# A change to a kernel

A Trainium2 kernel in Tile. Each change is traced through the code before it is run; then its result is given, and at the end why.

## The inputs

From the reference program:

~~~python
D_MODEL = 1024
BATCH = 1
SEQ = 128
DEPTH = 2
DEC_BATCH = 1
DEC_SEQ = 512
PAST_LEN = 128
GRID_W = 64
ROPE_BASE = 10000.0
EPS = 1e-6
NEG_INF = -1e30
Q_BLOCK = 128
N_BRANCH = 4
BRANCH_W = 256
A_HEADS = 4
A_KV_HEADS = 2
A_GROUP = A_HEADS // A_KV_HEADS
A_HD = 64
A_WINDOW = 128
A_SCALE = A_HD ** -0.5
B_HEADS = 4
B_Q_RANK = 192
B_KV_RANK = 128
B_NOPE = 64
B_ROPE = 32
B_VD = 64
B_SCALE = (B_NOPE + B_ROPE) ** -0.5
C_GROUPS = 4
C_GW = 64
C_WINDOWS = (2, 4, 8, 16)
D_HEADS = 4
D_DK = 64
D_DV = 64
D_CONV = 5
D_CHUNK = 64
FF_RAW = -(-8 * D_MODEL // 3)
D_FF = -(-FF_RAW // 256) * 256
IN_SIZES = (A_HEADS * A_HD, A_KV_HEADS * A_HD, A_KV_HEADS * A_HD,
            B_Q_RANK, B_KV_RANK, B_ROPE,
            C_GROUPS * C_GW,
            D_HEADS * (2 * D_DK + D_DV), D_HEADS * D_DV, 2 * D_HEADS, 2 * D_HEADS,
            N_BRANCH * D_MODEL)
P_IN = sum(IN_SIZES)
kernel_name = 'hybrid_prefix_diffusion_step'
~~~

The reference program's inputs, by name, type and shape:

~~~text
x_prompt: float32 [1, 128, 1024]
x_sample: float32 [1, 512, 1024]
cache_a_k: float32 [1, 2, 128, 2, 64]
cache_a_v: float32 [1, 2, 128, 2, 64]
cache_b_ckv: float32 [1, 2, 128, 128]
cache_b_krope: float32 [1, 2, 128, 32]
state_d_fwd: float32 [1, 2, 4, 64, 64]
state_d_bwd: float32 [1, 2, 4, 64, 64]
c: float32 [1, 1024]
c_ctx: float32 [1024]
w_mod: float32 [2, 1024, 6144]
b_mod: float32 [2, 6144]
g_pre1: float32 [2, 1024]
g_post1: float32 [2, 1024]
g_pre2: float32 [2, 1024]
g_post2: float32 [2, 1024]
w_in: float32 [2, 1024, 6256]
a_sink: float32 [2, 4]
b_g_cq: float32 [2, 192]
b_g_ckv: float32 [2, 128]
b_w_uq: float32 [2, 192, 384]
b_w_ukv: float32 [2, 128, 512]
c_w_pool: float32 [2, 4, 64, 64]
c_scale: float32 [2, 256]
d_conv: float32 [2, 5, 768]
d_a_log: float32 [2, 2, 4]
d_dt_bias: float32 [2, 2, 4]
d_g_norm: float32 [2, 64]
w_br: float32 [2, 4, 256, 1024]
w_o: float32 [2, 1024, 1024]
w_up: float32 [2, 1024, 5632]
w_down: float32 [2, 2816, 1024]
~~~

## The kernel

This version passes the check below. Parts that the changes do not touch are left out, as marked.

~~~python
from functools import partial
from itertools import chain
import numpy as np
import concourse.bass as bass
import concourse.tile as tile
from concourse import mybir
F32 = mybir.dt.float32
F32R = mybir.dt.float32r
I32 = mybir.dt.int32
AF = mybir.ActivationFunctionType
ALU = mybir.AluOpType
AX = mybir.AxisListType
PSUM = mybir.MemoryType.PSUM if hasattr(mybir, "MemoryType") else bass.MemoryType.PSUM
D = 1024
KT = 8
NS = 512
NTOK = 640
NT = 5
DEPTH = 2
HV = ((0, 384), (384, 256))
D_FF = 2816
FT = D_FF // 128
FGROUPS = ((0, 8), (8, 15), (15, 22))
BQ, BKV = 192, 128
EPS = 1e-6
A_SC = 64 ** -0.5
B_SC = 96 ** -0.5
C_AQ, C_AK, C_TM, C_CIN, C_QKV, C_Z, C_AB, C_GATE = 0, 256, 384, 864, 1120, 1888, 2144, 2160
NEG = -1e30
BLK = 32
MSTR = 129 * 128
SLOT = 1280
TG = 648
PRI_B, PRI_D = 700, 600
BG = 4
CONV_POOL = ()
O_ID, O_LE, O_GE = 0, 128, 256
O_LVL = 384
O_ONE = O_LVL + 128
CW = O_ONE + 128
O_GT, O_LT = CW, CW + 128
O_AM = CW + 256
CALL = O_AM + 256
# ... lines 44 to 46 left out
RS_F = RS_S0 ** 2, RS_S1 ** 2
RS_SEED = 1597463007.0 - 2.0 ** 31 + float(np.log2(-RS_S0)) * 2.0 ** 23
def host_constants():
# ... lines 50 to 65 left out
    for dim, o in ((64, 0), (32, 2)):
        nf = dim // 4
# ... lines 68 to 72 left out
        if dim == 64:
            rope[:, 0], rope[:, 1] = np.tile(cs, (2, 1)), np.tile(sn, (2, 1))
# ... lines 75 to 77 left out
    for gi, w in enumerate((2, 4, 8, 16)):
        for T, o in ((NS, 0), (128, NS)):
# ... lines 80 to 83 left out
def bc(ap, axis, n):
    a = ap.unsqueeze(axis)
    shape = list(a.shape)
    shape[axis] = n
    return a.to_broadcast(shape)
class Step:
    def __init__(self, nc, tc, pools, I, O):
        self.nc, self.tc, self.I, self.O = nc, tc, I, O
        self.sb, self.psp, self.dr = pools
        self.n = 0
        self.late = []
        self.dma = nc.sync
        self.bg = None
    def name(self, s):
        self.n += 1
        return f"{s}_{self.n}"
    BUFS = dict(raw=2, whi=3, wlo=3, acc=4, tg=2, cv=2, oh=4, X=2, T=2, U=4, V=2, P=4, dt=2, st=4)
    PSB = dict(g=3, s=2, c=1, t=1, o=1)
    def t(self, tag, shape, dt=F32, bufs=None):
        n = self.name(tag)
        return self.sb.tile(list(shape), dt, name=n, tag=tag, bufs=bufs or self.BUFS.get(tag, 1))
    def ps(self, tag):
        return self.psp.tile([128, 512], F32, name=self.name("ps" + tag), tag="ps" + tag, bufs=self.PSB[tag])
    def mm(self, out, lhsT, rhs, start=True, stop=True):
        return self.nc.tensor.matmul(out, lhsT, rhs, start=start, stop=stop, skip_group_check=True)
    def tr(self, out, in_):
        k = in_.shape[0]
        base = in_.base_partition() if hasattr(in_, "base_partition") else 0
        return self.nc.tensor.transpose(out, in_, self.ident[base:base + k, base:base + k])
    def wchunk(self, parts, a, b, tags=("whi", "wlo")):
        nc = self.nc
        raw = self.t("raw", [128, 1024])
        rv = raw[:, :a * b].rearrange("p (a b) -> p a b", b=b)
        for sl, src, *pp in parts:
            self.dma.dma_start(rv[pp[0] if pp else slice(0, 128), :, sl], src)
        hi, lo = (self.t(t, [128, 1024 if t[0] == "w" else SLOT], F32R)[:, :a * b] for t in tags)
        nc.scalar.activation(hi, raw[:, :a * b], AF.Copy)
        nc.vector.tensor_tensor(lo, raw[:, :a * b], hi, op=ALU.subtract)
        return hi.rearrange("p (a b) -> p a b", b=b), lo.rearrange("p (a b) -> p a b", b=b)
    def wchunk1(self, src):
        nc = self.nc
        raw = self.t("raw", [128, 1024])[:, :512]
        self.dma.dma_start(raw, src.rearrange("p k c -> p (k c)"))
        w = self.t("oh", [128, SLOT], F32R)[:, :1024].rearrange("p (a c) -> p a c", a=2)
        nc.scalar.activation(w[:, 0, :], raw, AF.Copy)
        nc.vector.tensor_tensor(w[:, 1, :], raw, w[:, 0, :], op=ALU.subtract)
        return w[:, 0:1, :], w[:, 1:2, :]
    def split(self, hi, lo, src, scale=None):
        nc = self.nc
        if scale is None:
            nc.scalar.activation(hi, src, AF.Copy)
            nc.vector.tensor_tensor(lo, src, hi, op=ALU.subtract)
        else:
            nc.scalar.activation(hi, src, AF.Copy, scale=scale)
            nc.vector.scalar_tensor_tensor(lo, src, scale, hi, op0=ALU.mult, op1=ALU.subtract)
    def fm(self, outs, w, h, nk, halves=(0, 1)):
        (whi, wlo), (hhi, hlo) = w, h
        for hf in halves:
            out, (o, sz) = outs[hf], HV[hf]
            for k in range(nk):
                for y, (wt, ht) in enumerate(((whi, hhi), (whi, hlo), (wlo, hhi))):
                    self.mm(out, wt(k), ht(k)[:, o:o + sz], k == 0 and y == 0, k == nk - 1 and y == 2)
    def fm_h(self, wch, hh, bank="g", outs=None, halves=(0, 1)):
        whi, wlo = wch
        if outs is None:
            outs = [self.ps(bank)[:, :n] for _, n in HV]
        self.fm(outs, (lambda k: whi[:, k, :], lambda k: wlo[:, k, :]),
                (lambda k: hh[0][:, k, :], lambda k: hh[1][:, k, :]), KT, halves)
        return outs
    def tmm(self, out, w, kws, hs, khs, tok, first, last):
        whi, wlo = w
        hhi, hlo = hs
        n = len(kws)
        ins = []
        for x, (kw, kh) in enumerate(zip(kws, khs)):
            a, b = hhi(kh)[:, tok * 128:tok * 128 + 128], hlo(kh)[:, tok * 128:tok * 128 + 128]
            for y, (l, r) in enumerate(((a, whi[:, kw, :]), (a, wlo[:, kw, :]), (b, whi[:, kw, :]))):
                ins.append(self.mm(out, l, r, first and x == 0 and y == 0, last and x == n - 1 and y == 2))
        return ins[0], ins[-1]
    def follow(self, ins, prev):
        self.tc.add_manual_dep(ins.ins, prev.ins.name,
                               mybir.DependencyInfo(mybir.DependencyClass.Sync, mybir.DependencyReason.DATA),
                               reason="order")
    def after(self, ins, prev):
        if prev is not None:
            self.tc.add_manual_dep(ins.ins, prev.ins.name,
                                   mybir.DependencyInfo(mybir.DependencyClass.NoSync, mybir.DependencyReason.SCHED_ONLY),
                                   reason="order")
    def keep(self, fns):
        prev = None
        for f in fns:
            ins = f()
            self.after(ins, prev)
            prev = ins
    def rsqrt(self, dst, ss, scale, eps=EPS):
        nc = self.nc
        sh = list(dst.shape)
# ... lines 181 to 183 left out
        def square():
            if sh[1:] == [1]:
                nc.vector.tensor_scalar(u, y, y, v, op0=ALU.mult, op1=ALU.mult)
            else:
                nc.vector.tensor_tensor(u, y, y, op=ALU.mult)
                nc.vector.tensor_tensor(u, u, v, op=ALU.mult)
# ... lines 190 to 197 left out
        nc, I = self.nc, self.I
# ... lines 199 to 204 left out
        raw = self.t("cs_raw", [128, 2, KT])
# ... lines 206 to 208 left out
        nc.scalar.activation(th, raw, AF.Tanh, scale=0.5)
        nc.vector.scalar_tensor_tensor(th, th, 1.0, raw, op0=ALU.add, op1=ALU.mult)
        nc.vector.tensor_scalar(self.cs[:, :, 0:2].rearrange("p k s -> p s k"), th, 0.5, None, op0=ALU.mult)
    def mod_begin(self, l):
        I = self.I
        M = dict(l=l, ga=self.dr.tile([2, 2, 1024], F32, name=self.name("ga")))
        M["gp"] = self.t("gp", [128, 2, KT], bufs=2)
        for w, n in enumerate(("g_pre1", "g_pre2")):
            self.dma.dma_start(M["gp"][:, w, :], I[n][l].rearrange("(k p) -> p k", p=128))
        M["A"] = self.t("modA", [128, 2, 2, KT], bufs=2)
        M["B"] = self.t("modB", [128, 2, 2, KT], bufs=2)
        return M
    def mod_bias(self, l, g):
        row = self.t("cv", [128, TG])[:, :512]
        for j in range(4):
            self.dma.dma_start(row[32 * j:32 * j + 32, :],
                               self.I["b_mod"][l, g * 2048 + j * 512:g * 2048 + j * 512 + 512].partition_broadcast(32))
        return row
    def mod_group(self, M, g, bank, tr_tag):
        nc, I, l = self.nc, self.I, M["l"]
        pb = self.ps(bank)
        def load(n):
            raw = self.t("V", [128, SLOT])[:, :1024].rearrange("p (j c) -> p j c", j=4)
            k, o = n % KT * 128, n // KT * 256
            self.dma.dma_start(raw, I["w_mod"][l, k:k + 128, g * 2048:g * 2048 + 2048]
                               .rearrange("p (j c) -> p j c", j=4)[:, :, o:o + 256])
            return raw
# ... lines 236 to 244 left out
        self.mod_finish(M, g, pb, self.mod_bias(l, g), tr_tag)
        yield
    def mod_group_v(self, M, g, bank, tr_tag):
        nc, I, l = self.nc, self.I, M["l"]
        pb = self.ps(bank)
        accs = []
        for j in range(4):
            acc = self.t("P", [128, SLOT])[:, :1024].rearrange("p (s c) -> p s c", s=2)
            accs.append(acc)
            for k in range(KT):
                raw = self.t("cv", [128, TG])[:, :512] if k % 2 else self.t("dt", [128, 512])
                c = g * 2048 + j * 512
                self.dma.dma_start(raw, I["w_mod"][l, k * 128:k * 128 + 128, c:c + 512])
                for s in range(2):
                    if k == 0:
                        nc.vector.tensor_scalar(acc[:, s, :], raw, self.cs[:, k, s:s + 1], None, op0=ALU.mult)
                    else:
                        nc.vector.scalar_tensor_tensor(acc[:, s, :], raw, self.cs[:, k, s:s + 1], acc[:, s, :],
                                                       op0=ALU.mult, op1=ALU.add)
                if k % 2 and (j, k) != (3, KT - 1):
                    yield
        self.keep([partial(nc.tensor.matmul, pb[32 * j:32 * j + 32, :512], self.sel[:, s, :], accs[j][:, s, :],
# ... lines 267 to 271 left out
        nc, I, l = self.nc, self.I, M["l"]
# ... lines 273 to 278 left out
        for kind, which, j0 in ops:
# ... lines 280 to 298 left out
    def prenorm(self, i, x, M, which, hh):
        nc = self.nc
        s = 0 if i < 4 else 1
        xn = self.t("P", [128, SLOT])[:, :1024]
        ss = self.t("ss", [128, 1], bufs=4)
        r = self.t("rr", [128, 1], bufs=4)
        nc.scalar.activation(xn, x, AF.Square, accum_out=ss)
        self.rsqrt(r, ss, 1.0 / D)
        nc.scalar.activation(xn, x, AF.Copy, scale=r)
        tps = [self.ps("t"), self.ps("c")]
        h32 = xn.rearrange("p (k t) -> p k t", k=KT)
        for k in range(KT):
            self.tr(tps[k // 4][:, (k % 4) * 128:(k % 4) * 128 + 128], h32[:, k, :])
        sl = slice(i * 128, i * 128 + 128)
        for q in range(2):
            for k in range(4 * q, 4 * q + 4):
                a, b = M["A"][:, which, s, k:k + 1], M["B"][:, which, s, k:k + 1]
                tp = tps[q][:, (k % 4) * 128:(k % 4) * 128 + 128]
                if k % 2:
                    nc.scalar.activation(h32[:, k, :], tp, AF.Identity, bias=b, scale=a)
                else:
                    nc.vector.tensor_scalar(h32[:, k, :], tp, a, b, op0=ALU.mult, op1=ALU.add)
            ks = slice(4 * q, 4 * q + 4)
            nc.scalar.activation(hh[0][:, ks, sl], h32[:, ks], AF.Copy)
            eng = nc.gpsimd if q == 0 else nc.vector
            eng.tensor_tensor(hh[1][:, ks, sl], h32[:, ks], hh[0][:, ks, sl], op=ALU.subtract)
    def first_loads(self, x_in):
        nc = self.nc
        xt = [self.t("X", [128, 2 * SLOT]).rearrange("p (k t) -> p k t", k=4) for _ in range(2)]
        for i in range(NT):
            x = self.t("V" if i < 2 else "oh", [128, SLOT])[:, :1024]
            self.dma.dma_start(x, x_in(i))
            xn = self.t("P", [128, SLOT])[:, :1024] if i % 2 else self.t("raw", [128, 1024])
            ss = self.t("ss", [128, 1], bufs=4)
            r = self.t("rr", [128, 1], bufs=4)
            nc.scalar.activation(xn, x, AF.Square, accum_out=ss)
            self.rsqrt(r, ss, 1.0 / D)
            nc.vector.tensor_scalar(xn, x, r, None, op0=ALU.mult)
            tps = [self.ps(t) for t in ("tc", "gg", "ss")[i % 3]]
            for k in range(KT):
                self.tr(tps[k // 4][:, (k % 4) * 128:(k % 4) * 128 + 128], xn[:, k * 128:k * 128 + 128])
            for q, cp in enumerate((nc.scalar.copy, nc.vector.tensor_copy)):
                cp(xt[q][:, :, i * 128:i * 128 + 128], tps[q].rearrange("p (k t) -> p k t", k=4))
        return xt
    def first_norm(self, xt, hh, M):
        nc, I, l = self.nc, self.I, M["l"]
        bias = self.t("oh", [128, SLOT])[:, :512].rearrange("p (c x) -> p c x", c=4)
        wm = I["w_mod"][l].rearrange("(k p) c -> p k c", p=128)
        for c in range(4):
# ... lines 348 to 382 left out
            yield ins
    def new_h(self):
        return self.t("hhi", [128, KT, NTOK], F32R), self.t("hlo", [128, KT, NTOK], F32R)
    def load_G(self, M, which):
        out = []
        for s in range(2):
            g = self.t("oh", [128, SLOT])[:, :1024]
            self.dma.dma_start(g, M["ga"][which, s].partition_broadcast(128))
            out.append(g)
        return out
    def layer_consts(self, l):
        nc, I, dma = self.nc, self.I, self.dma
        L = {}
# ... lines 396 to 421 left out
        return L
    def w_in(self, l, c0, n):
        return self.I["w_in"][l][:, c0:c0 + n].rearrange("(k p) c -> p k c", p=128)
    def tm_chunk(self, l, c):
        ks = slice(2 * c, 2 * c + 2)
        return self.wchunk([(slice(0, 480), self.w_in(l, C_TM, 480)[:, ks, :]),
                            (slice(480, 496), self.w_in(l, C_AB, 16)[:, ks, :])], 2, 496)
    def proj_tm(self, l, hh, norm):
        tmx = self.t("X", [128, 2 * SLOT])
        hs = (lambda k: hh[0][:, k, :], lambda k: hh[1][:, k, :])
        ps = [self.ps(t) for t in "gggss"]
        chs = {}
        def part(c, tiles):
            if c not in chs:
                chs[c] = self.tm_chunk(l, c)
            for i in tiles:
                ab = self.tmm(ps[i][:, :496], chs[c], (0, 1), hs, (2 * c, 2 * c + 1), i, c == 0, c == 3)
                if prev:
                    self.after(ab[0], prev[-1])
                    prev.append(ab[1])
# ... lines 442 to 472 left out
        return out, ab
    def fm_tile(self, l, hh, c0):
        ch = self.wchunk([(slice(0, 128), self.w_in(l, c0, 128))], KT, 128)
        r = self.fm_h(ch, hh)
        if self.bg:
            for _ in range(BG):
                next(self.bg, None)
        return r
    def mixer_c(self, l, hh, L):
        nc = self.nc
        W = 680
        rc = self.t("V", [128, SLOT])[:, :1280].rearrange("p (a t) -> p a t", a=2)
        self.dma.dma_start(rc, self.I["rcnt"])
        hi = self.t("oh", [128, SLOT], F32R)[:, :1280].rearrange("p (a t) -> p a t", a=2)
        lo = self.t("oh", [128, SLOT], F32R)[:, :1280].rearrange("p (a t) -> p a t", a=2)
# ... lines 488 to 525 left out
    def mixer_a(self, l, hh, L, tm):
        nc, I, O = self.nc, self.I, self.O
# ... lines 528 to 543 left out
        ps = self.fm_tile(l, hh, C_AK)
# ... lines 545 to 557 left out
        for src, dst in ((k[:, :NS], kr), (q[:, 0, :NS], qr[:, 0, :]), (q[:, 1, :NS], qr[:, 1, :])):
# ... lines 559 to 563 left out
        hi = self.t("oh", [128, SLOT], F32R)[:, :1280].rearrange("p (a t) -> p a t", a=2)
        lo = self.t("oh", [128, SLOT], F32R)[:, :1280].rearrange("p (a t) -> p a t", a=2)
        for i in range(NT):
# ... lines 567 to 571 left out
            W = nb * 128
            qs = slice(i * 128, i * 128 + 128)
            H = slice(0, 64), slice(64, 128)
            for g in range(2):
                sp = [self.ps("s") for _ in range(2)]
                def score(c, a):
                    o = sp[a][:, c * 128:c * 128 + 128]
                    if i == 4:
                        return self.mm(o, q[H[a], g, qs], k[H[a], qs])
                    if c == nb - 1:
                        return self.mm(o, q[H[a], g, qs], ck[H[a], :])
                    return self.mm(o, qr[H[a], g, qs], kr[H[a], kb[c] * 128:kb[c] * 128 + 128])
# ... lines 584 to 612 left out
    def mixer_b(self, l, L, tm):
        nc, I, O = self.nc, self.I, self.O
# ... lines 615 to 654 left out
        R = slice(64, 96)
# ... lines 656 to 668 left out
        self.dma.dma_start(wuq1, I["b_w_uq"][l, 128:192])
        def rope(dst, src):
            tmp = self.t("dt", [128, 512])
            nc.vector.stream_shuffle(tmp[R], src, SWAP8)
            nc.vector.tensor_tensor(tmp[R], tmp[R], rpt[R, 1, :], op=ALU.mult)
            nc.gpsimd.tensor_tensor(dst, src, rpt[R, 0, :], op=ALU.mult)
            nc.vector.tensor_tensor(dst, dst, tmp[R], op=ALU.add)
# ... lines 676 to 682 left out
        hi = self.t("oh", [128, SLOT], F32R)[:, :1280].rearrange("p (a t) -> p a t", a=2)
        lo = self.t("oh", [128, SLOT], F32R)[:, :1280].rearrange("p (a t) -> p a t", a=2)
# ... lines 685 to 751 left out
    def gdn_scalars(self, L, ab):
        nc = self.nc
        G = {}
        be = self.t("d_be", [128, NT, 8])
        nc.scalar.activation(be, ab[:, :, 0:8], AF.Tanh, scale=0.5)
        nc.vector.tensor_scalar(be, be, 0.5, 0.5, op0=ALU.mult, op1=ALU.add)
# ... lines 758 to 792 left out
        nc.vector.tensor_tensor(kg, kg, be, op=ALU.mult)
        return dict(be=be, g2=g2.bitcast(F32), eg=eg, kg=kg, el=el)
# ... lines 795 to 822 left out
    def mixer_d(self, l, L, G, pr, hi, lo):
        nc, I, O = self.nc, self.I, self.O
# ... lines 825 to 828 left out
        for w, dst in enumerate((qh_, kh_, vv)):
# ... lines 830 to 849 left out
        XT = Xm.rearrange("p d (i h) c -> p d h i c", h=2)
# ... lines 851 to 882 left out
        U, tmp = (x.rearrange("p (r c) -> p r c", c=BLK) for x in (pb, pt))
        blocks = lambda z: (z.rearrange("(b q) -> b q", q=BLK * 129)[:, :BLK * 128]
                            .rearrange("b (r c) -> b r c", c=128)[:, :, 0:BLK])
        P = slice(0, 40), slice(64, 104)
# ... lines 887 to 981 left out
        H = slice(0, 64), slice(64, 128)
        for n in range(NT):
            for d in range(2):
# ... lines 985 to 993 left out
                S = St[d]
# ... lines 995 to 1026 left out
        sz = self.t("cv", [128, TG])
        self.dma.dma_start(sz[:, 0:640], self.xd[l, pr, 3])
        sq = self.t("P", [128, SLOT])[:, :640]
        of = ob.rearrange("p i c -> p (i c)")
# ... lines 1031 to 1043 left out
    def gate(self, l, hh, m, n):
        gp = self.fm_tile(l, hh, C_GATE + m * D + n * 128)
        tg = self.t("tg", [128, TG])[:, :NTOK]
        for p, (o, sz) in zip(gp, HV):
            self.nc.scalar.activation(tg[:, o:o + sz], p, AF.Tanh, scale=0.5)
        return tg
    def gates_ahead(self, l, hh, m):
        for n in range(KT):
            self.dma.dma_start(self.gd[l, n], self.gate(l, hh, m, n))
    def gates(self, l, hh, m, br, acc, first, mix, ahead=False):
        nc = self.nc
        wb = {}
        for n in range(KT):
            if n % 4 == 0:
                src = self.I["w_br"][l, m][:, n * 128:n * 128 + 512]
                if m == 0:
                    src = src.rearrange("(a g d) c -> a d g c", a=2, g=2)
                    parts = [(slice(0, 512), src[a], slice(64 * a, 64 * a + 64)) for a in range(2)]
                else:
                    parts = [(slice(0, 512), src.rearrange("(k p) c -> p k c", p=128))]
                wb = self.wchunk(parts, 2, 512)
            if ahead:
                tg = self.t("tg", [128, TG])[:, :NTOK]
                self.dma.dma_start(tg, self.gd[l, n])
            else:
                tg = self.gate(l, hh, m, n)
            bp = [self.ps("g")[:, :sz] for _, sz in HV]
            cs = slice((n % 4) * 128, (n % 4) * 128 + 128)
            self.fm(bp, (lambda k: wb[0][:, k, cs], lambda k: wb[1][:, k, cs]),
                    (lambda k: br[0][:, k, :], lambda k: br[1][:, k, :]), 2)
            a = acc[n // 2][:, n % 2, :]
            for p, (o, sz) in zip(bp, HV):
                dst = a if first else tg
                nc.vector.scalar_tensor_tensor(dst[:, o:o + sz], tg[:, o:o + sz], 1.0, p, op0=ALU.add, op1=ALU.mult)
            if not first:
                nc.gpsimd.tensor_tensor(a, a, tg, op=ALU.add)
            if mix is not None:
                mh, ml = mix[n]
                self.split(mh, ml, a, 0.5)
    def x_load(self, src, i):
        x = self.t("V", [128, SLOT])[:, :1024]
        self.dma.dma_start(x, src(i))
        return x
    def out_proj(self, l, mix, M, xsrc, xdst, hh2):
        nc = self.nc
        G = self.load_G(M, 0)
        hs = (lambda k: mix[k][0], lambda k: mix[k][1])
        w = self.I["w_o"][l].rearrange("(k p) c -> p k c", p=128)
        ps = [self.ps(t) for t in "sscto"]
        for c in range(4):
            ch = self.wchunk([(slice(0, 512), w[:, 2 * c:2 * c + 2, 0:512])], 2, 512)
            for i in range(NT):
                self.tmm(ps[i], ch, (0, 1), hs, (2 * c, 2 * c + 1), i, c == 0, c == 3)
        t0, ss = [], []
        for i in range(NT):
            if i % 2 == 0:
                tt = self.t("acc", [128, SLOT])
            t = tt[:, (i % 2) * 512:(i % 2) * 512 + 512]
            nc.scalar.copy(t, ps[i])
            s = self.t("o_s2", [128, 2], bufs=6)
            j = self.t("tg", [128, TG])[:, :NTOK]
            nc.scalar.activation(j[:, :512], t, AF.Square, accum_out=s[:, 0:1])
            nc.gpsimd.tensor_tensor(t, t, G[0 if i < 4 else 1][:, 0:512], op=ALU.mult)
            t0.append(t)
            ss.append(s)
        chs = [self.wchunk([(slice(0, 512), w[:, 2 * c:2 * c + 2, 512:1024])], 2, 512,
                           ("whi", "wlo") if c < 3 else ("oh", "oh")) for c in range(4)]
        for i in range(NT):
            p = self.ps("g")
            for c in range(4):
                self.tmm(p, chs[c], (0, 1), hs, (2 * c, 2 * c + 1), i, c == 0, c == 3)
            self.post(i, t0[i], p, ss[i], G, xsrc, xdst, M, 1, hh2)
        return self.ffn_head(l, hh2)
    def post(self, i, t0, t1, s, G, xsrc, xdst, M, which, hh2):
        nc = self.nc
        x = self.x_load(xsrc, i)
        g = G[0 if i < 4 else 1]
        junk = self.t("dt", [128, 512])
        j = self.t("tg", [128, TG])[:, :512]
        nc.scalar.activation(junk, t1, AF.Square, accum_out=s[:, 1:2])
        nc.vector.tensor_tensor(j, t1, g[:, 512:1024], op=ALU.mult)
        r = self.t("rr", [128, 1], bufs=4)
        sa = self.t("ss", [128, 1], bufs=4)
        nc.vector.tensor_tensor(sa, s[:, 0:1], s[:, 1:2], op=ALU.add)
        self.rsqrt(r, sa, 1.0 / D)
        nc.vector.scalar_tensor_tensor(x[:, 0:512], t0, r, x[:, 0:512], op0=ALU.mult, op1=ALU.add)
        nc.vector.scalar_tensor_tensor(x[:, 512:1024], j, r, x[:, 512:1024], op0=ALU.mult, op1=ALU.add)
        self.dma.dma_start(xdst(i), x)
        if hh2 is not None:
            norm = lambda: self.prenorm(i, x, M, which, hh2)
            if i < 3:
                norm()
            else:
                self.late.append(norm)
    def up_chunk(self, l, c0, tags=("whi", "wlo")):
        return self.wchunk([(slice(0, 128), self.I["w_up"][l][:, c0:c0 + 128].rearrange("(k p) c -> p k c", p=128))], KT, 128, tags)
    def ffn_head(self, l, hh):
        head = {}
        for j, (n, up) in enumerate(((0, 0), (0, 1), (1, 0), (1, 1))):
            ch = self.up_chunk(l, up * D_FF + n * 128, ("whi", "wlo") if j < 3 else ("oh", "oh"))
            p = self.ps("s" if up else "g")[:, :HV[0][1]]
            self.fm_h(ch, hh, outs=[p, None], halves=(0,))
            head[n, up] = ch, p
            if j in (0, 1):
                self.late.pop(0)()
        return head
    def ffn(self, l, hh, head, M, Mn, xsrc, xdst, hh2, filler):
        step = lambda: next(filler, None) if filler is not None else None
        nc, I = self.nc, self.I
        wd = I["w_down"][l].rearrange("(k p) c -> p k c", p=128)
        ys = []
        G = None
        for gi, (f0, f1) in enumerate(FGROUPS):
            nf = f1 - f0
            parts = {}
            for nm in ("hi", "lo"):
                if nm == "hi":
                    tl = [self.t("X", [128, 2 * SLOT], F32R)[:, :2560].rearrange("p (a t) -> p a t", a=4) for _ in range(2)]
                else:
                    tl = [self.t(tg, [128, SLOT], F32R)[:, :1280].rearrange("p (a t) -> p a t", a=2)
                          for tg in ("T", "T", "U", "U")]
                per = 4 if nm == "hi" else 2
                parts[nm] = [tl[n // per][:, n % per, :] for n in range(nf)]
            for n in range(nf):
                gu = []
                for up in range(2):
                    bank = "s" if up else "g"
                    if gi == 0 and (n, up) in head:
                        ch, p = head[n, up]
                        outs = [p, self.ps(bank)[:, :HV[1][1]]]
                        self.fm_h(ch, hh, outs=outs, halves=(1,))
                    else:
                        outs = self.fm_h(self.up_chunk(l, up * D_FF + (f0 + n) * 128), hh, bank)
                    gu.append(outs)
                    if n < nf - 1:
                        step()
                gp, up = gu
                s = self.t("tg", [128, TG])[:, :NTOK]
                for p, (o, sz) in zip(gp, HV):
                    nc.scalar.activation(s[:, o:o + sz], p, AF.Silu)
                for p, (o, sz) in zip(up, HV):
                    nc.vector.tensor_tensor(s[:, o:o + sz], s[:, o:o + sz], p, op=ALU.mult)
                self.split(parts["hi"][n], parts["lo"][n], s)
            hs = (lambda k: parts["hi"][k], lambda k: parts["lo"][k])
            kc = [(k, min(k + 2, nf)) for k in range(0, nf, 2)]
            last = gi == len(FGROUPS) - 1
            for half in range(2):
                co = half * 512
                mk = lambda a, b: self.wchunk([(slice(0, 512), wd[:, f0 + a:f0 + b, co:co + 512])], b - a, 512)
                if gi == 0 and half == 0:
                    for i in range(NT):
                        if i < 4:
                            ys.append(self.t("acc", [128, SLOT])[:, :1024])
                        else:
                            ys.append(self.t("oh", [128, SLOT])[:, :1024])
                if last and half == 1:
                    G = self.load_G(M, 1)
                    for i in range(NT):
                        y = ys[i][:, :512]
                        nc.gpsimd.tensor_tensor(y, y, G[0 if i < 4 else 1][:, 0:512], op=ALU.mult)
                    chs = [mk(a, b) if b - a == 2 else self.wchunk1(wd[:, f0 + a:f0 + b, co:co + 512]) for a, b in kc]
                    for i in range(NT):
                        p = self.ps("g")
                        for ci, (a, b) in enumerate(kc):
                            self.tmm(p, chs[ci], range(b - a), hs, range(a, b), i, ci == 0, ci == len(kc) - 1)
                        y = ys[i]
                        nc.vector.tensor_tensor(y[:, 512:], y[:, 512:], p, op=ALU.add)
                        self.post(i, y[:, :512], y[:, 512:], self.ffs[i], G, xsrc, xdst, Mn, 0, hh2)
                else:
                    ps = [self.ps(b) for b in ("ssctg" if half == 0 else "ggssc")]
                    for ci, (a, b) in enumerate(kc):
                        ch = mk(a, b)
                        step()
                        for i in range(NT):
                            self.tmm(ps[i], ch, range(b - a), hs, range(a, b), i, ci == 0, ci == len(kc) - 1)
                    for i in range(NT):
                        y = ys[i][:, co:co + 512]
                        if gi == 0:
                            nc.scalar.copy(y, ps[i])
                        else:
                            nc.vector.tensor_tensor(y, y, ps[i], op=ALU.add)
                    if last:
                        self.ffs = []
                        for i in range(NT):
                            s = self.t("o_s2", [128, 2], bufs=6)
                            j = self.t("tg", [128, TG])[:, :NTOK]
                            nc.scalar.activation(j[:, :512], ys[i][:, :512], AF.Square, accum_out=s[:, 0:1])
                            self.ffs.append(s)
    def run(self):
        nc, I, O, tc = self.nc, self.I, self.O, self.tc
        cst = self.t("cst", [128, CW])
# ... lines 1235 to 1239 left out
        xs = self.dr.tile([2, NTOK, D], F32, name="xs")
        n = 10 * MSTR
        self.z1 = [self.dr.tile([n], F32, name=f"z1_{d}") for d in range(2)]
        self.z2 = [[self.dr.tile([n], F32, name=f"z2_{d}_{w}") for w in range(2)] for d in range(2)]
        self.xd = self.dr.tile([DEPTH, 2, 4, 128, NTOK], F32, name="xd")
        self.gd = self.dr.tile([DEPTH, KT, 128, NTOK], F32, name="gd")
        def x_in(i):
            return I["x_sample"][0, i * 128:i * 128 + 128] if i < 4 else I["x_prompt"][0]
        def y_out(i):
            return O["y_sample"][0, i * 128:i * 128 + 128] if i < 4 else O["y_prompt"][0]
        def x_mid(w):
            return lambda i: xs[w, i * 128:i * 128 + 128]
        hh = self.new_h()
        xt = self.first_loads(x_in)
        self.conditioning()
        M = self.mod_begin(0)
        norm = self.first_norm(xt, hh, M)
        xsrc = x_in
        for l in range(DEPTH):
# ... lines 1259 to 1267 left out
            L = self.layer_consts(l)
# ... lines 1269 to 1273 left out
            G = self.gdn_scalars(L, ab)
# ... lines 1275 to 1296 left out
            mh = [self.t("X", [128, 2 * SLOT], F32R)[:, :2560].rearrange("p (a t) -> p a t", a=4) for _ in range(2)]
            ml = [self.t(tg, [128, SLOT], F32R)[:, :1280].rearrange("p (a t) -> p a t", a=2) for tg in ("T", "T", "U", "U")]
            mix = [(mh[k // 4][:, k % 4, :], ml[k // 2][:, k % 2, :]) for k in range(KT)]
            self.gates(l, hh, 3, (dh, dl), acc, False, mix, ahead=True)
            hh = self.new_h()
            head = self.out_proj(l, mix, M, xsrc, x_mid(0), hh)
            Mn = None
            filler = None
            if l + 1 < DEPTH:
                Mn = self.mod_begin(l + 1)
                filler = chain(*(self.mod_group_v(Mn, g, "o", "t") for g in range(3)))
            nh = self.new_h() if l + 1 < DEPTH else None
            dst = x_mid(1) if l + 1 < DEPTH else y_out
            self.ffn(l, hh, head, M, Mn, x_mid(0), dst, nh, filler)
            xsrc, hh, M = x_mid(1), nh, Mn
_INS = ["x_prompt", "x_sample", "cache_a_k", "cache_a_v", "cache_b_ckv", "cache_b_krope", "state_d_fwd", "state_d_bwd",
# ... lines 1313 to 1315 left out
_OUTS = [("y_prompt", (1, 128, 1024)), ("y_sample", (1, 512, 1024)), ("new_cache_a_k", (1, 2, 128, 2, 64)),
# ... lines 1317 to 1319 left out
def kernel(**inputs):
# ... lines 1321 to 1323 left out
    arrays, I, O = {}, {}, {}
# ... lines 1325 to 1328 left out
    for name, a in arrays.items():
        I[name[3:]] = nc.dram_tensor(name, a.shape, mybir.dt.from_np(a.dtype), kind="ExternalInput").ap()
    for name, shape in _OUTS:
        O[name] = nc.dram_tensor(f"out_{name}", shape, F32, kind="ExternalOutput").ap()
    with tile.TileContext(nc) as tc:
        with tc.tile_pool(name="sb", bufs=1) as sb, \
                tc.tile_pool(name="ps", bufs=1, space=bass.MemoryType.PSUM) as psp, \
                tc.tile_pool(name="dr", bufs=1, space=bass.MemoryType.DRAM) as dr:
# ... lines 1337 to 1340 left out
~~~

## The check

Each version is built for the chip and then run in the instruction-level simulator with its race detector on. The run must end, and the outputs must be finite and agree with the reference within bounds. A version can fail by a data race, a semaphore race, a deadlock, NaN or inf, wrong values, a read of memory that it has not written, or a refusal by the build. The simulator fills memory that was never written with NaN and refuses most reads of bytes that still belong to an earlier tile. Tile gives a tile its slot at its first write; tiles of one tag take their slots in the order in which the code first writes them, while other ready work may be reordered; a deadlock over slots is found when the kernel is built. The race detector takes semaphore waits and drains, with what follows from them, as order. Queue order serves between TensorE's matmuls and transposes, except in the row-tile case below; on another engine it does not order a compute instruction's write after an earlier compute instruction's read, whatever the distance. It also counts as data races, when nothing orders them, two engines on one PSUM bank and 32-partition quadrant, reads included; two matmuls from different row tiles of one tiling mode into one bank and quadrant; and two Pool instructions in which different Q7 cores both read or both write the same 16 partitions, the cores being counted from each operand's start partition. A wait on an engine's compute instruction covers its earlier compute instructions. Most reads of SBUF or PSUM bytes last written under another tensor's name are refused, padding included.

## Change 1, to the kernel above

~~~diff
--- before.py
+++ after.py
@@ -20,7 +20,10 @@
 HV = ((0, 384), (384, 256))
 D_FF = 2816
 FT = D_FF // 128
-FGROUPS = ((0, 8), (8, 15), (15, 22))
+FGROUPS = ((0, 2), (2, 6), (6, 10), (10, 14), (14, 18), (18, 22))
+TH = NTOK // 2
+PRODUCTS = 1, 5, 6, 2, 7, 3, 4
+HEAD = 1, 2, 5, 6, 3, 7, 4
 BQ, BKV = 192, 128
 EPS = 1e-6
 A_SC = 64 ** -0.5
@@ -92,12 +95,15 @@
         self.sb, self.psp, self.dr = pools
         self.n = 0
         self.late = []
+        self.wn = 0
+        self.h32 = {}
+        self.quarter = None
         self.dma = nc.sync
         self.bg = None
     def name(self, s):
         self.n += 1
         return f"{s}_{self.n}"
-    BUFS = dict(raw=2, whi=3, wlo=3, acc=4, tg=2, cv=2, oh=4, X=2, T=2, U=4, V=2, P=4, dt=2, st=4)
+    BUFS = dict(raw=3, whi=3, wlo=3, acc=4, tg=2, cv=2, oh=4, X=2, T=2, U=4, V=2, P=4, dt=2, st=4)
     PSB = dict(g=3, s=2, c=1, t=1, o=1)
     def t(self, tag, shape, dt=F32, bufs=None):
         n = self.name(tag)
@@ -120,14 +126,14 @@
         nc.scalar.activation(hi, raw[:, :a * b], AF.Copy)
         nc.vector.tensor_tensor(lo, raw[:, :a * b], hi, op=ALU.subtract)
         return hi.rearrange("p (a b) -> p a b", b=b), lo.rearrange("p (a b) -> p a b", b=b)
-    def wchunk1(self, src):
+    def wchunk1(self, src, tags):
         nc = self.nc
         raw = self.t("raw", [128, 1024])[:, :512]
         self.dma.dma_start(raw, src.rearrange("p k c -> p (k c)"))
-        w = self.t("oh", [128, SLOT], F32R)[:, :1024].rearrange("p (a c) -> p a c", a=2)
-        nc.scalar.activation(w[:, 0, :], raw, AF.Copy)
-        nc.vector.tensor_tensor(w[:, 1, :], raw, w[:, 0, :], op=ALU.subtract)
-        return w[:, 0:1, :], w[:, 1:2, :]
+        hi, lo = (self.t(t, [128, TG], F32R)[:, :512] for t in tags)
+        nc.scalar.activation(hi, raw, AF.Copy)
+        nc.vector.tensor_tensor(lo, raw, hi, op=ALU.subtract)
+        return hi.unsqueeze(1), lo.unsqueeze(1)
     def split(self, hi, lo, src, scale=None):
         nc = self.nc
         if scale is None:
@@ -252,7 +258,7 @@
             acc = self.t("P", [128, SLOT])[:, :1024].rearrange("p (s c) -> p s c", s=2)
             accs.append(acc)
             for k in range(KT):
-                raw = self.t("cv", [128, TG])[:, :512] if k % 2 else self.t("dt", [128, 512])
+                raw = self.t("V", [128, SLOT])[:, :512]
                 c = g * 2048 + j * 512
                 self.dma.dma_start(raw, I["w_mod"][l, k * 128:k * 128 + 128, c:c + 512])
                 for s in range(2):
@@ -319,9 +325,14 @@
                 else:
                     nc.vector.tensor_scalar(h32[:, k, :], tp, a, b, op0=ALU.mult, op1=ALU.add)
             ks = slice(4 * q, 4 * q + 4)
+            if which:
+                continue
             nc.scalar.activation(hh[0][:, ks, sl], h32[:, ks], AF.Copy)
             eng = nc.gpsimd if q == 0 else nc.vector
             eng.tensor_tensor(hh[1][:, ks, sl], h32[:, ks], hh[0][:, ks, sl], op=ALU.subtract)
+        if which:
+            self.norm_blocks(i, h32, hh)
+            return h32
     def first_loads(self, x_in):
         nc = self.nc
         xt = [self.t("X", [128, 2 * SLOT]).rearrange("p (k t) -> p k t", k=4) for _ in range(2)]
@@ -1131,104 +1142,221 @@
         self.dma.dma_start(xdst(i), x)
         if hh2 is not None:
             norm = lambda: self.prenorm(i, x, M, which, hh2)
-            if i < 3:
+            if which == 0:
+                if i < 3:
+                    norm()
+                else:
+                    self.late.append(norm)
+            elif i < 2:
                 norm()
+            elif i == 2:
+                h32 = norm()
+                self.late.append(lambda: (self.more_hb(hh2), self.combine(i, h32, hh2)))
             else:
-                self.late.append(norm)
-    def up_chunk(self, l, c0, tags=("whi", "wlo")):
-        return self.wchunk([(slice(0, 128), self.I["w_up"][l][:, c0:c0 + 128].rearrange("(k p) c -> p k c", p=128))], KT, 128, tags)
-    def ffn_head(self, l, hh):
+                self.late.insert(2 * i - 6, lambda: self.h32.__setitem__(i, norm()))
+                self.late.append(lambda: self.combine(i, self.h32.pop(i), hh2))
+    def new_hb(self):
+        t = [self.t(n, [128, KT, NTOK], F32R).rearrange("p a t -> p (a t)") for n in ("hhi", "hlo")]
+        blk = lambda x, j: x[:, j * SLOT:j * SLOT + SLOT].rearrange("p (k t) -> p k t", k=4)
+        return {p: (blk(t[0], j), blk(t[1], j)) for j, p in enumerate((1, 2, 3, 5))}
+    def more_hb(self, hb):
+        for p in (6, 7):
+            x = self.t("X", [128, 2 * SLOT], F32R)
+            hb[p] = tuple(x[:, j * SLOT:j * SLOT + SLOT].rearrange("p (k t) -> p k t", k=4) for j in range(2))
+        hb[4] = tuple(self.t("T", [128, SLOT], F32R).rearrange("p (k t) -> p k t", k=4) for _ in range(2))
+    def norm_blocks(self, i, h32, hb):
+        nc = self.nc
+        for a, b in ((i * 128, min(i * 128 + 128, TH)), (max(i * 128, TH), i * 128 + 128)):
+            if a >= b:
+                continue
+            second = a >= TH
+            src, dst = slice(a - i * 128, b - i * 128), slice(a - TH * second, b - TH * second)
+            for q in range(2):
+                if second and q == 0:
+                    continue
+                hi, lo = hb[3 if second else 1 + q]
+                v = h32[:, 4 * q:4 * q + 4, src]
+                nc.scalar.activation(hi[:, :, dst], v, AF.Copy)
+                eng = nc.gpsimd if q == 0 else nc.vector
+                eng.tensor_tensor(lo[:, :, dst], v, hi[:, :, dst], op=ALU.subtract)
+    def combine(self, i, h32, hb):
+        nc = self.nc
+        a, b = max(i * 128, TH), i * 128 + 128
+        n = b - a
+        src, dst = slice(a - i * 128, 128), slice(a - TH, b - TH)
+        b12, b22 = h32[:, 0:4, src], h32[:, 4:8, src]
+        ts = [self.t("P", [128, SLOT])[:, :8 * n].rearrange("p (x k t) -> p x k t", x=2, k=4) for _ in range(2)]
+        t5, t6, t7, t4 = ts[0][:, 0], ts[0][:, 1], ts[1][:, 0], ts[1][:, 1]
+        sub = lambda o, x, y, op=ALU.subtract: nc.vector.tensor_tensor(o, x, y, op=op)
+        def parts(p, t):
+            hi, lo = hb[p]
+            nc.scalar.activation(hi[:, :, dst], t, AF.Copy)
+            sub(lo[:, :, dst], t, hi[:, :, dst])
+        sub(t5, b12, hb[1][0][:, :, dst])
+        sub(t5, t5, hb[1][1][:, :, dst])
+        parts(5, t5)
+        sub(t6, b22, t5)
+        parts(6, t6)
+        sub(t7, b22, b12)
+        parts(7, t7)
+        sub(t4, hb[2][0][:, :, dst], t6)
+        sub(t4, t4, hb[2][1][:, :, dst], ALU.add)
+        parts(4, t4)
+    def up_pair(self, l, c0, hb, silu, E, order):
+        nc = self.nc
+        w = self.I["w_up"][l][:, c0:c0 + 256].rearrange("(k p) c -> p k c", p=128)
+        raw = []
+        for q in range(2):
+            r = self.t("raw", [128, 1024]).rearrange("p (k c) -> p k c", k=4)
+            self.dma.dma_start(r, w[:, 4 * q:4 * q + 4, :])
+            raw.append(r)
+        (A11, A21), (A12, A22) = ((r[:, :, 0:128], r[:, :, 128:256]) for r in raw)
+        s1 = self.t("dt", [128, 512]).rearrange("p (k c) -> p k c", k=4)
+        tt = lambda o, x, y, op: nc.vector.tensor_tensor(o, x, y, op=op)
+        done = set()
+        def operand(p):
+            if p == 5 or p in (6, 7, 3) and 5 not in done:
+                tt(s1, A21, A22, ALU.add)
+                done.add(5)
+            if p in (6, 7, 3) and 6 not in done:
+                tt(A21, A11, A21, ALU.subtract)
+                tt(A11, s1, A11, ALU.subtract)
+                done.add(6)
+            if p == 3:
+                tt(A12, A12, A11, ALU.subtract)
+            src = {1: A11, 2: A12, 3: A12, 4: A22, 5: s1, 6: A11, 7: A21}[p]
+            self.wn += 1
+            t = self.t(("whi", "wlo")[self.wn % 2], [128, 1024], F32R)
+            hi, lo = (t[:, o:o + 512].rearrange("p (k c) -> p k c", k=4) for o in (0, 512))
+            nc.scalar.activation(hi, src, AF.Copy)
+            tt(lo, src, hi, ALU.subtract)
+            return hi, lo
+        eA, eB = E
+        t1, t2 = slice(0, TH), slice(TH, NTOK)
+        X = Y = Z = None
+        for p in order:
+            whi, wlo = operand(p)
+            hhi, hlo = hb[p]
+            if p == 1:
+                X = self.ps("g")[:, :TH]
+            elif p == 2:
+                Y = self.ps("s")[:, :TH]
+            elif p == 5:
+                Z = self.ps("s")[:, :TH]
+            out = {2: Y, 5: Z, 3: Z}.get(p, X)
+            for k in range(4):
+                for y, (a, b) in enumerate(((whi, hhi), (whi, hlo), (wlo, hhi))):
+                    self.mm(out, a[:, k, :], b[:, k, :], p in (1, 2, 5) and k == 0 and y == 0, k == 3 and y == 2)
+            if p == 1:
+                nc.scalar.copy(eA[:, t1], X)
+            elif p == 5:
+                nc.scalar.copy(eB[:, t1], Z)
+            elif p == 6:
+                nc.scalar.copy(eA[:, t2], X)
+            elif p == 2:
+                tt(eA[:, t1], eA[:, t1], Y, ALU.add)
+            elif p == 7:
+                nc.scalar.copy(eB[:, t2], X)
+                tt(eB[:, t2], eB[:, t2], eB[:, t1], ALU.add)
+            elif p == 3:
+                tt(eA[:, t2], eA[:, t2], Z, ALU.add)
+            if p in (3, 4) and {3, 4} <= set(order[:order.index(p) + 1]):
+                if silu:
+                    nc.scalar.activation(eA, eA, AF.Silu)
+                    nc.scalar.activation(eB[:, t2], eB[:, t2], AF.Silu)
+                    nc.scalar.activation(eB[:, t1], X, AF.Silu)
+                else:
+                    self.quarter = X
+            yield
+    def pair_tiles(self, n, up):
+        if n % 2 == 0:
+            return [self.t(("tg", "cv")[up], [128, TG])[:, :NTOK] for _ in range(2)]
+        e = self.t("oh", [128, SLOT])
+        return [e[:, :NTOK], e[:, NTOK:2 * NTOK]]
+    def ffn_head(self, l, hb):
         head = {}
-        for j, (n, up) in enumerate(((0, 0), (0, 1), (1, 0), (1, 1))):
-            ch = self.up_chunk(l, up * D_FF + n * 128, ("whi", "wlo") if j < 3 else ("oh", "oh"))
-            p = self.ps("s" if up else "g")[:, :HV[0][1]]
-            self.fm_h(ch, hh, outs=[p, None], halves=(0,))
-            head[n, up] = ch, p
-            if j in (0, 1):
-                self.late.pop(0)()
+        late = self.late
+        self.late = []
+        for j, (n, up) in enumerate(((0, 0), (0, 1), (1, 0))):
+            E = self.pair_tiles(n, up)
+            g = self.up_pair(l, up * D_FF + n * 256, hb, not up, E, HEAD)
+            head[n, up] = g, E
+            next(g)
+            next(g)
+            if late:
+                late.pop(0)()
+        while late:
+            late.pop(0)()
         return head
-    def ffn(self, l, hh, head, M, Mn, xsrc, xdst, hh2, filler):
-        step = lambda: next(filler, None) if filler is not None else None
+    def ffn(self, l, hb, head, M, Mn, xsrc, xdst, hh2, filler):
+        def step(k=1):
+            for _ in range(k if filler is not None else 0):
+                next(filler, None)
         nc, I = self.nc, self.I
         wd = I["w_down"][l].rearrange("(k p) c -> p k c", p=128)
         ys = []
-        G = None
+        t1, t2 = slice(0, TH), slice(TH, NTOK)
         for gi, (f0, f1) in enumerate(FGROUPS):
             nf = f1 - f0
-            parts = {}
-            for nm in ("hi", "lo"):
-                if nm == "hi":
-                    tl = [self.t("X", [128, 2 * SLOT], F32R)[:, :2560].rearrange("p (a t) -> p a t", a=4) for _ in range(2)]
-                else:
-                    tl = [self.t(tg, [128, SLOT], F32R)[:, :1280].rearrange("p (a t) -> p a t", a=2)
-                          for tg in ("T", "T", "U", "U")]
-                per = 4 if nm == "hi" else 2
-                parts[nm] = [tl[n // per][:, n % per, :] for n in range(nf)]
-            for n in range(nf):
-                gu = []
+            parts = {"hi": [], "lo": []}
+            for n in range(f0 // 2, f1 // 2):
+                Es = []
                 for up in range(2):
-                    bank = "s" if up else "g"
-                    if gi == 0 and (n, up) in head:
-                        ch, p = head[n, up]
-                        outs = [p, self.ps(bank)[:, :HV[1][1]]]
-                        self.fm_h(ch, hh, outs=outs, halves=(1,))
+                    if (n, up) in head:
+                        g, E = head[n, up]
                     else:
-                        outs = self.fm_h(self.up_chunk(l, up * D_FF + (f0 + n) * 128), hh, bank)
-                    gu.append(outs)
-                    if n < nf - 1:
-                        step()
-                gp, up = gu
-                s = self.t("tg", [128, TG])[:, :NTOK]
-                for p, (o, sz) in zip(gp, HV):
-                    nc.scalar.activation(s[:, o:o + sz], p, AF.Silu)
-                for p, (o, sz) in zip(up, HV):
-                    nc.vector.tensor_tensor(s[:, o:o + sz], s[:, o:o + sz], p, op=ALU.mult)
-                self.split(parts["hi"][n], parts["lo"][n], s)
+                        E = self.pair_tiles(n, up)
+                        g = self.up_pair(l, up * D_FF + n * 256, hb, not up, E, PRODUCTS)
+                    for _ in g:
+                        pass
+                    Es.append(E)
+                    step()
+                (sA, sB), (uA, uB) = Es
+                nc.vector.tensor_tensor(sA, sA, uA, op=ALU.mult)
+                nc.vector.tensor_tensor(sB[:, t2], sB[:, t2], uB[:, t2], op=ALU.mult)
+                nc.vector.tensor_tensor(sB[:, t1], sB[:, t1], self.quarter, op=ALU.mult)
+                hi, lo = (self.t("U", [128, SLOT], F32R).rearrange("p (a t) -> p a t", a=2) for _ in range(2))
+                for a, v in enumerate((sA, sB)):
+                    self.split(hi[:, a, :], lo[:, a, :], v)
+                    parts["hi"].append(hi[:, a, :])
+                    parts["lo"].append(lo[:, a, :])
             hs = (lambda k: parts["hi"][k], lambda k: parts["lo"][k])
-            kc = [(k, min(k + 2, nf)) for k in range(0, nf, 2)]
-            last = gi == len(FGROUPS) - 1
-            for half in range(2):
-                co = half * 512
-                mk = lambda a, b: self.wchunk([(slice(0, 512), wd[:, f0 + a:f0 + b, co:co + 512])], b - a, 512)
-                if gi == 0 and half == 0:
-                    for i in range(NT):
-                        if i < 4:
-                            ys.append(self.t("acc", [128, SLOT])[:, :1024])
-                        else:
-                            ys.append(self.t("oh", [128, SLOT])[:, :1024])
-                if last and half == 1:
-                    G = self.load_G(M, 1)
-                    for i in range(NT):
-                        y = ys[i][:, :512]
-                        nc.gpsimd.tensor_tensor(y, y, G[0 if i < 4 else 1][:, 0:512], op=ALU.mult)
-                    chs = [mk(a, b) if b - a == 2 else self.wchunk1(wd[:, f0 + a:f0 + b, co:co + 512]) for a, b in kc]
-                    for i in range(NT):
-                        p = self.ps("g")
-                        for ci, (a, b) in enumerate(kc):
-                            self.tmm(p, chs[ci], range(b - a), hs, range(a, b), i, ci == 0, ci == len(kc) - 1)
-                        y = ys[i]
-                        nc.vector.tensor_tensor(y[:, 512:], y[:, 512:], p, op=ALU.add)
-                        self.post(i, y[:, :512], y[:, 512:], self.ffs[i], G, xsrc, xdst, Mn, 0, hh2)
-                else:
+            if gi == 0:
+                ys = [self.t("acc" if i < 4 else "oh", [128, SLOT])[:, :1024] for i in range(NT)]
+            mk = lambda k, co: self.wchunk([(slice(0, 512), wd[:, f0 + k:f0 + k + 2, co:co + 512])], 2, 512)
+            if gi < len(FGROUPS) - 1:
+                for half in range(2):
+                    co = half * 512
                     ps = [self.ps(b) for b in ("ssctg" if half == 0 else "ggssc")]
-                    for ci, (a, b) in enumerate(kc):
-                        ch = mk(a, b)
-                        step()
+                    for k in range(0, nf, 2):
+                        ch = mk(k, co)
+                        step(3)
                         for i in range(NT):
-                            self.tmm(ps[i], ch, range(b - a), hs, range(a, b), i, ci == 0, ci == len(kc) - 1)
+                            self.tmm(ps[i], ch, (0, 1), hs, (k, k + 1), i, k == 0, k == nf - 2)
                     for i in range(NT):
                         y = ys[i][:, co:co + 512]
                         if gi == 0:
                             nc.scalar.copy(y, ps[i])
                         else:
                             nc.vector.tensor_tensor(y, y, ps[i], op=ALU.add)
-                    if last:
-                        self.ffs = []
-                        for i in range(NT):
-                            s = self.t("o_s2", [128, 2], bufs=6)
-                            j = self.t("tg", [128, TG])[:, :NTOK]
-                            nc.scalar.activation(j[:, :512], ys[i][:, :512], AF.Square, accum_out=s[:, 0:1])
-                            self.ffs.append(s)
+                continue
+            G = self.load_G(M, 1)
+            chs = [[(mk(k, co), (0, 1), (k, k + 1)) for k in range(0, nf, 2)] for co in (0,)]
+            chs.append([(mk(0, 512), (0, 1), (0, 1))])
+            chs[1] += [(self.wchunk1(wd[:, f0 + k:f0 + k + 1, 512:1024], ("tg", "cv")), (0,), (k,)) for k in range(2, nf)]
+            for i in range(NT):
+                s = self.t("o_s2", [128, 2], bufs=6)
+                for half in range(2):
+                    p = self.ps("g")
+                    for j, (ch, kw, kh) in enumerate(chs[half]):
+                        self.tmm(p, ch, kw, hs, kh, i, j == 0, j == len(chs[half]) - 1)
+                    y = ys[i][:, half * 512:half * 512 + 512]
+                    nc.vector.tensor_tensor(y, y, p, op=ALU.add)
+                    if half == 0:
+                        j = self.t("dt", [128, 512])
+                        nc.scalar.activation(j, y, AF.Square, accum_out=s[:, 0:1])
+                        nc.gpsimd.tensor_tensor(y, y, G[0 if i < 4 else 1][:, 0:512], op=ALU.mult)
+                self.post(i, ys[i][:, :512], ys[i][:, 512:], s, G, xsrc, xdst, Mn, 0, hh2)
     def run(self):
         nc, I, O, tc = self.nc, self.I, self.O, self.tc
         cst = self.t("cst", [128, CW])
@@ -1298,7 +1426,7 @@
             ml = [self.t(tg, [128, SLOT], F32R)[:, :1280].rearrange("p (a t) -> p a t", a=2) for tg in ("T", "T", "U", "U")]
             mix = [(mh[k // 4][:, k % 4, :], ml[k // 2][:, k % 2, :]) for k in range(KT)]
             self.gates(l, hh, 3, (dh, dl), acc, False, mix, ahead=True)
-            hh = self.new_h()
+            hh = self.new_hb()
             head = self.out_proj(l, mix, M, xsrc, x_mid(0), hh)
             Mn = None
             filler = None
~~~

### Trace

1. The hunks in order.
- Constants: six `FGROUPS` (2, 4, 4, 4, 4, 4 row blocks), `TH` = 320, product orders `PRODUCTS` and `HEAD`.
- `__init__`, `BUFS`: counter `wn`, dict `h32`, `quarter`; tag `raw` goes from 2 to 3 slots.
- `wchunk1`: hi and lo become `[128, TG]` F32R tiles under the given tags (`tg`, `cv`).
- `mod_group_v`: its loads move to tag `V`.
- `prenorm`: for `which` = 1 the split goes to `norm_blocks` and `h32` (tag `P`) is returned.
- `post`: the `late` queue is filled in a new order. New `new_hb` (`hhi`, `hlo`), `more_hb` (`X`, `T`), `combine` (`P`), `up_pair` (`raw`, `dt`, `whi`/`wlo`, banks `g`, `s`), `pair_tiles` (`tg`, `cv`, `oh`). `ffn_head` and `ffn` are rewritten.
- `run`: `new_hb()` replaces `new_h()` before `out_proj`.

2. SBUF space. Bytes per partition from the printed tags: raw 12288, whi+wlo 24576, acc 20480, tg+cv 10368, oh 20480, X 20480, T 10240, U 20480, V 10240, P 20480, dt 4096, hhi+hlo 40960, cst 2560, total 217728. With raw at 2 slots the sum is 213632, already above the roughly 208 KiB (212992) that the Trainium skill's "SBUF — State Buffer" gives as usable after the descriptor scratch. The working limit therefore lies higher, at most the 229376 active bytes, which leaves 11648. The tiles of `layer_consts`, `conditioning` and the mixers are left out, so the total cannot be closed. The growth is 4096 bytes.

3. Who writes the `hb` blocks? `hhi` flattened is 8·640 = 5120 = 4·`SLOT`, each block `[4, 320]`. In `norm_blocks`, i=0 fills columns 0:128 of `hb[1]`, `hb[2]`; i=1 fills 128:256; i=2 fills 256:320 and `hb[3]` 0:64; i=3 and i=4 fill `hb[3]` 64:192 and 192:320. `combine` uses the same `dst` ranges for blocks 5, 6, 7, 4 and reads `hb[1]`, `hb[2]` there, written by tiles 0 to 2. All 320 columns of all seven blocks have a writer. The GpSimd subtract has SBUF operands that all start at partition 0.

4. The `late` queue and tag `P` (4 slots). i=2 gives [c2]; i=3 `insert(0)` and append give [n3, c2, c3]; i=4 `insert(2)` gives [n3, c2, n4, c3, c4]. At c2: h32(2), h32(3), two `ts` = 4. c2 frees three; n4 takes one; c3 again holds 4; c4 holds 3. `self.h32.pop(i)` follows its `__setitem__` in both cases. It fits exactly.

5. Algebra of `up_pair`. `s1` = A21+A22; A21 becomes A11−A21; A11 becomes s1−A11; A12 becomes A12−that. `t5` = B12−B11, `t6` = B22−t5, `t7` = B22−B12, `t4` = B21−t6. With Mp the product p: `eA[t1]` = M1+M2; X runs M1, +M6, +M7, +M4, with the sign of the last carried by `t4`; `eA[t2]` = (M1+M6)+(M5+M3); `eB[t2]` = (M1+M6+M7)+M5; `eB[t1]` = final X. These are the four quarters of the Winograd form. In both orders p1 precedes the overwrite of A11 and p2 precedes that of A12. X, Y, Z are separate PSUM tiles with `start` on p = 1, 2, 5 only, and `tt(eA, eA, Y)` has one PSUM input. Values are consistent.

6. Tag `raw` in `ffn_head`. The first `next(g)` runs `r = self.t("raw", [128, 1024])` and its `dma_start` twice. The head opens three generators and advances each by two products only:
- (0,0): r0 (A11, A21), r1 (A12, A22)
- (0,1): r2, r3
- (1,0): r4, r5

There are three slots, so r0, r1, r2 fill them. r3 gets a slot only when one of them has lost its last reader. Which readers remain? For r0: operands 5, 6 and 7 of (0,0). For r1: operands 5, 3 and 4 of (0,0). For r2: operands 5, 6, 7 of (0,1). All are written in `ffn`, at `for _ in g: pass`. Ready work may be reordered, so the question is whether these can run ahead of the head's waiting operands.

7. The operand tiles. `t = self.t(("whi", "wlo")[self.wn % 2], ...)` after `self.wn += 1`. In layer 0:
- wn 1 wlo: (0,0) p1, reads r0
- wn 2 whi: (0,0) p2, reads r1
- wn 3 wlo: (0,1) p1, reads r2
- wn 4 whi: (0,1) p2, reads A12 in r3
- wn 5 wlo: (1,0) p1, reads r4
- wn 6 whi: (1,0) p2, reads r5
- wn 7 wlo p5, wn 8 whi p6, wn 9 wlo p3, wn 10 whi p7, wn 11 wlo p4 of (0,0)
- wn 12 to 16: the rest of (0,1)

Tiles of one tag are first written in code order. The first write of each is `nc.scalar.activation(hi, src, AF.Copy)`.
- Freeing r0 needs that copy for wn 8 and wn 10, both `whi`, both behind wn 4, whose source is r3.
- Freeing r1 needs wn 9 and wn 11, both `wlo`, behind wn 5, whose source is r4; r4 is first written after r3.
- Freeing r2 needs p6 and p7 of (0,1), wn 13 and wn 15, both `wlo`, also behind wn 5.

Every slot that r3 could take is held by a reader that is itself behind r3. The `late` calls between the generators use `P`, `X`, `T` and release no `raw` tile. The cycle holds on every schedule.

8. Remaining slots, briefly. Bank `g`: three X tiles in the head against `g=3`; (0,0) frees its X at the last Silu, before pair (1,1) asks for one. Bank `s`: each Y is freed by its add, each Z by `tt(eA[:, t2], eA[:, t2], Z, ALU.add)`. `dt`: `s1` is first written at p5, one generator at a time. `U`: two tiles a pair, at most two pairs a group, 4 slots. `oh`: `ys[4]` plus two pair tiles, later `ys[4]` plus two `G`. Last group: three `mk` chunks fill `whi`/`wlo`; two `wchunk1` tiles fill `tg`, so `j` in `post` waits for the matmuls of tile 4. Those need only `g` banks, freed by `tensor_tensor(y, y, p)` ahead of `post`, so this stalls and resolves. The tail of `mod_group_v`, `mod_finish` and the consumer of `late` at the next layer's start are left out.

9. Weighing. Coverage, `P` counts and the arithmetic hold. The space total is open, and a refusal for space would come ahead of anything else, but the printed lines do not show it. The slot cycle of steps 6 and 7 is certain: six `raw` tiles are opened in the head against three slots, and their release is chained through the `whi`/`wlo` write order back to r3. The version is expected to stop at build time with a slot deadlock in layer 0's `ffn_head`.

Verdict before the run: it deadlocks (chance of passing: 5 in 100).

### Result

The version deadlocked.

~~~text
DeadlockException: Deadlock detected!
Tile st0_2606_16604 (needed by I-16605, InstMemset from kernel.py::1015) is waiting for a slot of tag 'st0' of pool 'sb' (bufs=2); all of that tag's slots are held by st0_2599_16573, st0_2603_16595.
Tile st1_2610_16621 (needed by I-16622, InstMemset from kernel.py::1015) is waiting for a slot of tag 'st1' of pool 'sb' (bufs=2); all of that tag's slots are held by st1_2602_16586, st1_2607_16612.
Tile raw_1256_7729 (needed by I-7730, InstDMACopy from kernel.py::1211) is waiting for a slot of tag 'raw' of pool 'sb' (bufs=3); all of that tag's slots are held by raw_1239_7652, raw_1240_7654, raw_1255_7727.
Tile T_1971_12618 (needed by I-12619, InstMemset from kernel.py::503) is waiting for a slot of tag 'T' of pool 'sb' (bufs=2); all of that tag's slots are held by T_1264_7768, T_1265_7769.
Tile pso_1432_8868 (needed by I-9691, InstMatmult from kernel.py::181) is waiting for a slot of tag 'pso' of pool 'ps' (bufs=1); all of that tag's slots are held by pso_1299_7988.
Tile P_1557_9719 (needed by I-9722, InstTensorScalarPtr from kernel.py::266) is waiting for a slot of tag 'P' of pool 'sb' (bufs=4); all of that tag's slots are held by P_1433_8869, P_1450_8948, P_1476_9180, P_1541_9622.
Tile V_1560_9728 (needed by I-9729, InstDMACopy from kernel.py::263) is waiting for a slot of tag 'V' of pool 'sb' (bufs=2); all of that tag's slots are held by V_1558_9720, V_1559_9724.
If the tiles on a line above must be live at the same time, raise bufs= for their tag or give some of them another tag.
  line 1461, in kernel: with tile.TileContext(nc) as tc:
~~~

## Trying a fix

Steps 6 and 7 found it: `raw_1256`, line 1211's DMA, is r3; `raw_1239`, `raw_1240` and `raw_1255` are r0, r1 and r2. The later head pairs need four other buffers; `U` supplies them, and `ffn` drains those pairs before needing their slots.

~~~diff
--- before.py
+++ after.py
@@ -1203,10 +1203,10 @@
         sub(t4, t4, hb[2][1][:, :, dst], ALU.add)
         parts(4, t4)
-    def up_pair(self, l, c0, hb, silu, E, order):
+    def up_pair(self, l, c0, hb, silu, E, order, rtag="raw"):
         nc = self.nc
         w = self.I["w_up"][l][:, c0:c0 + 256].rearrange("(k p) c -> p k c", p=128)
         raw = []
         for q in range(2):
-            r = self.t("raw", [128, 1024]).rearrange("p (k c) -> p k c", k=4)
+            r = self.t(rtag, [128, 1024 if rtag == "raw" else SLOT])[:, :1024].rearrange("p (k c) -> p k c", k=4)
             self.dma.dma_start(r, w[:, 4 * q:4 * q + 4, :])
             raw.append(r)
@@ -1280,5 +1280,5 @@
         for j, (n, up) in enumerate(((0, 0), (0, 1), (1, 0))):
             E = self.pair_tiles(n, up)
-            g = self.up_pair(l, up * D_FF + n * 256, hb, not up, E, HEAD)
+            g = self.up_pair(l, up * D_FF + n * 256, hb, not up, E, HEAD, "U" if j else "raw")
             head[n, up] = g, E
             next(g)
~~~

The head then holds two `raw` and four `U` tiles. `ml` gives up its two `U` slots after `out_proj`; pair 0's parts take those of (0,1), and pair 1's follow the draining of (1,0). No tag grows, so space is unchanged. The risk is a left-out holder of `U`, or a value, race or slot fault that the first deadlock hid; the printed tags otherwise balance. Chance of passing: 77 in 100.

The patched version passed the check.

The run confirms the slot cycle as the cause and `U` as able to carry the four later weight tiles; the patched version was not run on a chip. The patch cures the fault for the check: the holders no longer block the waiting loads. It keeps all three paused generators, but (1,0) keeps two `U` slots until `ffn` drains it. Opening only (0,0) in `ffn_head`, and the two later pairs in `ffn`, would be another place to mend; that was not run.

## Why change 1 failed

The rule is Tile's: a slot comes at the first write, and tiles of one tag are first written in code order, so the last readers of a tag's holders can be stuck, through the tiles that they write, behind a reader of the very tile that waits for their slot. In the passing kernel `wchunk` and `wchunk1` consumed each of their `raw` tiles at once with one copy and one subtract, so no weight tile in `raw` outlived its chunk.

On a chip. The build stops while the instructions are being ordered, so no program exists and nothing reaches a chip.

The trace in hindsight. Steps 6 and 7 decided it, and they hold on the deadlock. Step 6 lists the readers of r0 incompletely: operand 3 also reads `A11`, through `tt(A12, A12, A11, ALU.subtract)`, and the same holds for r2; this only adds readers and leaves the cycle as traced. The tag alternation in step 7 (odd `wn` gives `wlo`) and the sums of step 2 (217728, 213632, 11648) recount. Step 2 left space open because the mixer tiles, among others, are left out; the patched version keeps `raw` at 3 slots, so that growth fits. Step 8 could not check the left-out tail of `mod_group_v` and `mod_finish`, and said so; the run of the patched version showed no second fault there.

To carry over. Where a change opens several generators and advances each only part way, count the tiles per tag that stay live across the pause against `bufs`, and check whether their last readers write tiles that stand, in their own tag's order, behind a reader of the tile still waiting, or of a later tile of its tag, as the `wlo` tiles of step 7 stand behind the reader of r4. The build deadlocks when this holds for every holder of the tag.
